# A change to a kernel

A Trainium2 kernel in raw Bass. Each change is traced through the code before it is run; then its result is given, and at the end why.

## The inputs

From the reference program:

~~~python
D_MODEL = 1024
BATCH = 1
SEQ = 256
DEPTH = 2
CHUNK = 64
PLE_DIM = 256
NORM_EPS = 1e-6
A_HEADS = 8
A_KV_HEADS = 2
A_GROUP = A_HEADS // A_KV_HEADS
A_HEAD_DIM = 64
A_WINDOW = 128
A_WINDOW_CHUNKS = A_WINDOW // CHUNK
ROPE_THETA = 10000.0
B_HEADS = 4
B_HEAD_DIM = 128
B_WIDTH = B_HEADS * B_HEAD_DIM
B_CONV = 4
C_WIDTH = 512
C_BLOCKS = 8
C_BLOCK_DIM = C_WIDTH // C_BLOCKS
C_CONV = 4
LRU_C = 8.0
PEER_HEADS = 8
PEER_NKEYS = 128
PEER_EXPERTS = PEER_NKEYS * PEER_NKEYS
PEER_QDIM = 256
PEER_HALF = PEER_QDIM // 2
PEER_TOPK = 16
PEER_TOKEN_BLOCK = 128
A_Q_DIM = A_HEADS * A_HEAD_DIM
A_KV_DIM = A_KV_HEADS * A_HEAD_DIM
IN_SIZES = (A_Q_DIM, A_KV_DIM, A_KV_DIM, 3 * B_WIDTH, B_HEADS, B_HEADS, B_WIDTH, C_WIDTH, C_WIDTH, D_MODEL, D_MODEL, D_MODEL)
IN_COLS = sum(IN_SIZES)
kernel_name = 'hybrid_swa_deltanet_rglru_peer_trunk'
~~~

The reference program's inputs, by name, type and shape:

~~~text
x: float32 [1, 256, 1024]
p: float32 [2, 1, 256, 256]
positions: int32 [1, 256]
norm_mix: float32 [2, 1024]
w_in: float32 [2, 1024, 6920]
attn_sinks: float32 [2, 8]
dn_conv: float32 [2, 4, 1536]
dn_a_log: float32 [2, 4]
dn_dt_bias: float32 [2, 4]
dn_norm: float32 [2, 128]
lru_conv_w: float32 [2, 4, 512]
lru_conv_b: float32 [2, 512]
lru_w_a: float32 [2, 8, 64, 64]
lru_b_a: float32 [2, 512]
lru_w_i: float32 [2, 8, 64, 64]
lru_b_i: float32 [2, 512]
lru_lambda: float32 [2, 512]
w_branch_a: float32 [2, 512, 1024]
w_branch_b: float32 [2, 512, 1024]
w_branch_c: float32 [2, 512, 1024]
w_out: float32 [2, 1024, 1024]
norm_ffn: float32 [2, 1024]
peer_w_q: float32 [2, 1024, 2048]
peer_sub_keys: float32 [2, 8, 2, 128, 128]
peer_u: float32 [2, 16384, 1024]
peer_v: float32 [2, 16384, 1024]
norm_ple: float32 [2, 1024]
ple_w_gate: float32 [2, 1024, 1024]
ple_w_proj: float32 [2, 256, 1024]
norm_final: float32 [1024]
~~~

## The kernel

This version passes the check below. Parts that the changes do not touch are left out, as marked.

~~~python
from contextlib import ExitStack
import numpy as np
import concourse.bass as bass
from concourse import mybir
D_MODEL, SEQ, DEPTH, CHUNK = 1024, 256, 2, 64
A_HEADS, A_KV, A_DH = 8, 2, 64
B_HEADS, B_DH, C_WIDTH = 4, 128, 512
PLE_DIM = 256
HEADS, NKEYS, TOPK = 8, 128, 16
EPS = 1e-6
ROPE_THETA = 10000.0
LRU_C = 8.0
P = 128
KT = D_MODEL // P
MT_ = SEQ // P
RING = 4
HIGHS = 2
STREAM = ([f"bqkv{i}" for i in range(6)] + ["aq0", "aq1", "akv", "cx0", "cx1", "bg0", "lru", "bg1"]
# ... lines 19 to 27 left out
AT = {name: n for n, name in enumerate(STREAM)}
UNIT = {"bqkv": 0, "aq": 12, "ak": 16, "av": 17, "cx": 18, "bg": 22, "cy": 26, "ga": 30, "gb": 38, "gc": 46}
NUNIT = 54
PROJ = [name for name in STREAM[:AT["wa0"]] if name != "lru"]
USE = {name: n + (4 if AT[name] > AT["lru"] else 0) for n, name in enumerate(PROJ)}
# ... lines 33 to 39 left out
MOVING, _at = {}, 0
for _name, _n in [("norm1", 4), ("ya", 2), ("yc", 2), ("ob", 2), ("mix", 4), ("norm2", 4), ("coef", 64), ("norm3", 4)]:
    MOVING[_name] = _at
# ... lines 43 to 48 left out
NCONST = _at
# ... lines 50 to 55 left out
NMIXC = _at
# ... lines 57 to 64 left out
def build_trunk(nc, stream, small_dram, p_dram, x_in, pos_in, const_in, mixc_dram, out):
# ... lines 66 to 70 left out
    ADD, SUB, MUL, MAX = ALU.add, ALU.subtract, ALU.mult, ALU.max
    ctx = ExitStack()
    with ctx:
        start_of = {}
        def sb(name, shape, dt=f32):
            start_of[name] = (nc.sbuf_base + 31) // 32 * 32
            return ctx.enter_context(nc.sbuf_tensor(name, shape, dt))
        def over_(name, shape, dt, under, words=0):
            return nc.alloc_sbuf_tensor_at(name, shape, dt, offset=start_of[under] + 4 * words)
# ... lines 80 to 84 left out
        n_low = over_("n_low", [P, KT, SEQ], f32r, "n")
        n_high = sb("n_high", [P, KT, SEQ], f32r)
        big = sb("big", [P, 32768])
        const = sb("const", [P, NCONST])
        mixc = sb("mixc", [P, NMIXC])
# ... lines 90 to 99 left out
        bank = [ctx.enter_context(nc.psum_tensor(f"bank{i}", [P, 512], f32)) for i in range(8)]
        def c(name):
            a, b = CONST[name] if name in CONST else MIXC[name]
            return (const if name in CONST else mixc)[:, a:b]
# ... lines 104 to 106 left out
        def area(at, *shape):
            size = int(np.prod(shape))
            v = big[:, at:at + size]
            if len(shape) == 2:
                v = v.rearrange("p (a b) -> p a b", a=shape[0])
            elif len(shape) == 3:
                v = v.rearrange("p (a b c) -> p a b c", a=shape[0], b=shape[1])
            return v
        def two(b):
            return bank[b][:, :].rearrange("p (u t) -> p u t", u=2)
        def four(b):
            return bank[b][:, :].rearrange("p (u t) -> p u t", u=4)
        ident, ones, tri = c("ident"), c("ones"), c("tri")
# ... lines 120 to 155 left out
        ob_high = over_("ob_high", [P, 4, SEQ], f32r, "big", G0)
        ob_low = over_("ob_low", [P, 4, SEQ], f32r, "big", G0 + 1024)
        act_h = area(0, NKEYS, SEQ)
        Q0 = 16384
        qt = area(Q0, 16, SEQ)
        sub = area(Q0 + 4096, 2, 2048)
        sub2 = area(Q0 + 8192, 2048)
        cand = area(Q0 + 12288, 2048)
# ... lines 164 to 170 stand in the diff
        halff = area(Q0 + 2304, 2, P)
        picks = picks_[:, :, :].rearrange("p (m k) c -> p m k c", m=2)
        gsum = area(Q0 + 3328, 2, HEADS)
        mx = tiny[:, 0:16].rearrange("p (m a) -> p m a", m=2)
        nmx = tiny[:, 16:32].rearrange("p (m a) -> p m a", m=2)
        den = tiny[:, 32:48].rearrange("p (m a) -> p m a", m=2)
# ... lines 177 to 185 left out
        lrs = tiny[:, 228:232]
        lrn = tiny[:, 232:236]
        rn = tiny[:, 240:256]
        on = tiny[:, 256:264]
        rq = tiny[:, 264:266]
# ... lines 191 to 198 stand in the diff
        PLE_BANKS = (6, 7, 0, 1)
        def sem(name):
            return ctx.enter_context(nc.semaphore(name))
        slot = [sem(f"slot{i}") for i in range(RING)]
        names = """
            ple_in used coef_ready n_ready low_ready x_low sq_added squares sums rms_inv rstd_full
            hot_ready gates_full pj_free wba_low ba_full rot_full l2sq_ready l2_sums alpha_ready g_full
# ... lines 206 to 213 left out
        S = {name: sem(name) for name in names}
        layer_sems = range(slot[0].num, S[names[-1]].num + 1)
        assert len(layer_sems) == RING + len(names)
# ... lines 217 to 231 left out
            def link(self, ins):
                self.n += 1
                ins.then_inc(self.chain, 1)
                self.engine.wait_ge(self.chain, self.n)
# ... lines 236 to 243 left out
        def spread(b):
            for m in range(MT_):
                last = nc.tensor.matmul(bank[b][:, 256 + m * P:256 + (m + 1) * P], rq[:, m:m + 1].to_broadcast([P, P]),
                                        ident, start=True, stop=True)
            return last
        with nc.Block() as block:
            @block.sync
            def _(sync):
# ... lines 252 to 256 left out
                sync.dma_start(mixc[:, :], mixc_dram).then_inc(mixc_in, 16)
# ... lines 258 to 260 left out
            def _(dve):
# ... lines 262 to 286 left out
            def _(pool):
# ... lines 288 to 296 left out
            def _(pe):
# ... lines 298 to 304 left out
            def _(act):
# ... lines 306 to 313 left out
                for unit in range(2):
                    cols = slice(unit * 1024, (unit + 1) * 1024)
                    nc.scalar.activation(high[0][:, cols], ring[0][:, cols], ACT.Copy).then_inc(first["high"], 1)
                act.wait_ge(first["sums"], 1)
                root_of(5).then_inc(first["root"], 1)
        with nc.Fori(0, DEPTH) as layer:
            with nc.Block() as block:
                @block.sync
                def _(sync):
# ... lines 323 to 327 left out
                    with sync.Fori(1, NPAIR // RING) as lap:
                        for i in range(RING):
                            sync.wait_ge(S["used"], (lap - 1) * (2 * RING) + 2 * (i + 1))
                            load(i, layer * NPAIR + lap * RING + i)
                    sync.wait_ge(S["coef_ready"], 2 * GROUPS)
                    sync.dma_start(mixc[:, :], mixc_dram).then_inc(mixc_in, 16)
                    sync.wait_ge(S["n_ready"], 12)
                    sync.dma_start(small[:, :], small_dram[1 - layer]).then_inc(small_in, 16)
                    for i in range(AHEAD):
                        sync.wait_ge(S["used"], 2 * (AT["pg0"] + i + 1))
                        load(i, (1 - layer) * NPAIR + i, ahead[i])
                @block.tensor
                def _(pe):
                    mmul = nc.tensor.matmul
                    def arrived(pair, lap=None):
                        i, k = pair % RING, 16 * (pair // RING + (pair % RING >= AHEAD))
                        pe.wait_ge(slot[i], k if lap is None else lap * 16 + k)
                        return ring[i]
                    def parts(pair, unit, lap=None):
                        k = split_units(pair, unit)
                        if pair:
                            pe.wait_ge(S["low_ready"], k if lap is None else lap * (2 * RING) + k)
                        return high[pair % HIGHS], low[pair % RING]
                    def moving(name, step=None):
                        pe.wait_ge(S["x_low"], MOVING[name] + step + 1)
                    def product(dst, w, at, x_high, x_low, first, final, loose=False):
                        w_high, w_low = w[0][:, at:at + P], w[1][:, at:at + P]
# ... lines 355 to 360 stand in the diff
                        pe.wait_ge(S["squares"], 4 * k + 4)
                        sums_of_squares(b, (6, 7)).then_inc(S["sums"], 1)
                    def norm_spread(k, b):
                        pe.wait_ge(S["rms_inv"], k + 1)
                        spread(b).then_inc(S["rstd_full"], 1)
                    def gates(b, group):
                        pe.wait_ge(S["hot_ready"], group + 1)
                        for k in range(4):
                            for part_ in range(3):
                                last = mmul(bank[6 + b][:, k * HALF:(k + 1) * HALF], hot1[b][:, k, :],
                                            hot2[b][:, k, part_, :], start=part_ == 0, stop=part_ == 2)
                        last.then_inc(S["gates_full"], 1)
                    def project(name, lap=None, fresh=None, base=0, group=None):
                        pair, use = AT[name], USE[name]
                        if use >= 2:
                            pe.wait_ge(S["pj_free"], use - 1 if lap is None else lap * RING + (use - 1))
                        dst = two(base + use % 2)
                        if fresh:
                            w = [parts(pair, u) for u in range(2)]
                            for t in range(KT):
                                if t % 2 == 0:
                                    moving(fresh, t // 2)
                                for u in range(2):
                                    last = product(dst[:, u, :], w[u], (u * KT + t) * P, n_high[:, t, :], n_low[:, t, :],
                                                   not t and not u, t == KT - 1, loose=True)
                            last.then_inc(S["used"], 2)
                            return
                        for u in range(2):
                            if group is not None:
                                gates(u, group + u)
                            w = parts(pair, u, lap)
                            for t in range(KT):
                                last = product(dst[:, u, :], w, (u * KT + t) * P, n_high[:, t, :], n_low[:, t, :],
                                               t == 0, t == KT - 1)
# ... lines 395 to 400 stand in the diff
                    pe.wait_ge(S["wba_low"], 1)
                    for m in range(MT_):
                        for t in range(KT):
                            cols = slice(t * 8, (t + 1) * 8)
                            for k, (x, w) in enumerate(((n_high, wba_high), (n_low, wba_high), (n_high, wba_low))):
                                last = mmul(bank[3][:, m * 8:(m + 1) * 8], x[:, t, m * P:(m + 1) * P], w[:, cols],
# ... lines 407 to 410 left out
                    pe.wait_ge(S["pj_free"], 9)
                    for u in range(5):
                        last = mmul(two(4 + u // 2)[:, u % 2, :], c("rot"), z[:, 12 + u, :], start=True, stop=True)
                    last.then_inc(S["rot_full"], 1)
                    for m in range(MT_):
                        last = nc.tensor.transpose(bank[7][:, m * P:(m + 1) * P], z[:, 17, m * P:(m + 1) * P], ident)
# ... lines 417 to 435 left out
                    for u in range(8):
                        for m in range(MT_):
                            k = 2 * u + m
                            last = mmul(two(4 + u // 2)[:, u % 2, m * P:(m + 1) * P], rn[:, k:k + 1].to_broadcast([P, P]),
                                        ident, start=True, stop=True)
# ... lines 441 to 443 left out
                    for k in range(8):
                        use = USE["lru"] + k // 2
                        if k % 2 == 0:
                            pe.wait_ge(S["pj_free"], use - 1)
# ... lines 448 to 451 left out
                    last.then_inc(S["used"], 2)
                    project("bg1")
                    pe.wait_ge(S["g_dif"], 1)
                    for m in range(MT_):
                        if m:
                            pe.wait_ge(S["qkn_ready"], 1)
                        for hd in range(A_HEADS):
                            half_ = slice(64 * (hd // 4), 64 * (hd // 4) + 64)
# ... lines 460 to 588 left out
                    for q, (name, y) in enumerate((("wa0", "ya"), ("wa1", "ya"), ("wc0", "yc"), ("wc1", "yc"),
# ... lines 590 to 593 left out
                        for u in range(2):
# ... lines 595 to 599 left out
                            last.then_inc(S["used"], 1)
# ... lines 601 to 615 left out
                    for tiles in (range(0, 4), range(4, 8)):
                        for i, b in enumerate((7, 2)):
                            for u in range(2):
                                if not tiles[0]:
                                    wo_parts[i, u] = parts(AT[f"wo{i}"], u)
                                for t in tiles:
                                    if not i and not u and t % 2 == 0:
                                        moving("mix", t // 2)
                                    last = product(two(b)[:, u, :], wo_parts[i, u], (u * KT + t) * P, n_high[:, t, :],
                                                   n_low[:, t, :], t == 0 and not u, t == KT - 1, loose=True)
                                if tiles[0]:
                                    last.then_inc(S["used"], 1)
                    for i, b in ((2, 3), (3, 4)):
                        if i == 2:
                            pe.wait_ge(S["br_read"], 6)
                        for u in range(2):
                            w = parts(AT[f"wo{i}"], u)
                            for t in range(KT):
# ... lines 634 to 641 stand in the diff
                    pe.wait_ge(S["pj_free"], USE["u0"])
                    for m in range(MT_):
                        for hs in range(16):
                            b = 2 + (4 * m + hs // 4) % 6
                            if m and hs == 8:
                                pe.wait_ge(S["sub_ready"], 2)
                            last = mmul(four(b)[:, hs % 4, :], qt[:, hs, m * P:(m + 1) * P],
# ... lines 649 to 651 left out
                    last.then_inc(S["used"], 2)
                    with pe.Fori(0, 7) as lap:
                        for i in range(RING):
# ... lines 655 to 657 left out
                    for m in range(MT_):
                        for k in range(3):
                            last = nc.tensor.transpose(four(6 + m)[:, k, :], picks[:, m, k, :], ident)
# ... lines 661 to 666 left out
                    def values(v, lap=None, first=False, final=False, group=None):
                        pair = AT["v0"] + v
                        k = MOVING["coef"] + v + 1
                        for e in range(2):
                            if group is not None:
                                gates(e, group + e)
                            if not e:
                                pe.wait_ge(S["x_low"], k if lap is None else lap * RING + k)
# ... lines 675 to 680 left out
                            last.then_inc(S["used"], 1)
# ... lines 682 to 691 left out
                    pe.wait_ge(S["x_low"], MOVING["coef"] + 64)
                    last_parts = [parts(AT["v63"], e) for e in range(2)]
                    for t in range(KT):
                        for e in range(2):
                            last = product(two(2 + t // 2)[:, t % 2, :], last_parts[e], (e * KT + t) * P,
                                           n_high[:, 6 + e, :], n_low[:, 6 + e, :], False, e == 1, loose=True)
                        if t % 2 and t < KT - 1:
                            last.then_inc(S["v_full"], 1)
                    last.then_inc(S["used"], 2)
                    w = arrived(AT["pp"])
                    pe.wait_ge(S["ple_in"], 16)
                    for t in range(KT):
# ... lines 704 to 706 left out
                            norm_spread(1, 2)
                        for k in range(2):
                            at = (t * 2 + k) * P
                            last = mmul(two(PLE_BANKS[t // 2])[:, t % 2, :], w[:, at:at + P], ple[:, k, :],
                                        start=k == 0, stop=k == 1)
# ... lines 712 to 718 stand in the diff
                    A = nc.scalar.activation
                    o = Order(act, S["achain"])
                    def used(units, lap=None):
                        act.wait_ge(S["used"], units if lap is None else lap * (2 * RING) + units)
                    def split(pair, unit, lap=None):
                        if pair in WHOLE or pair > NPAIR:
                            return
                        if not unit:
                            i, k = pair % RING, 16 * (pair // RING + (pair % RING >= AHEAD))
# ... lines 728 to 731 left out
                            else:
                                act.wait_ge(slot[i], k if lap is None else lap * 16 + k)
                        if pair >= HIGHS:
                            used(2 * (pair - HIGHS) + unit + 1, lap)
                        cols = slice(unit * 1024, (unit + 1) * 1024)
                        A(high[pair % HIGHS][:, cols], ring[pair % RING][:, cols], ACT.Copy).then_inc(S["high_ready"], 1)
                    def empty(name, out_, func, lap=None, base=0):
# ... lines 739 to 741 left out
                        A(out_, two(base + use % 2), func).then_inc(S["pj_free"], 1)
                        split(pair + HIGHS, 1, lap)
                    def split_moving(dst, src):
                        A(dst, src, ACT.Copy).then_inc(S["x_high"], 1)
# ... lines 746 to 756 left out
                    def square(k, i):
                        act.wait_ge(S["h_new"], 4 * k + i + 1)
                        A(sq[:, 2 * i:2 * i + 2, :], h[:, 2 * i:2 * i + 2, :], ACT.Square).then_inc(S["squares"], 1)
# ... lines 760 to 768 left out
                    def silu(i):
                        act.wait_ge(S["conv_ready"], i + 1)
                        A(cv[:, 2 * i:2 * i + 2, :], cv[:, 2 * i:2 * i + 2, :], ACT.Silu).then_inc(S["silu_ready"], 1)
                    A(wba_high[:, :], s("wba"), ACT.Copy).then_inc(S["wba_split"], 1)
# ... lines 773 to 781 left out
                    A(l2[:, :, :], cv[:, 0:8, :], ACT.Square).then_inc(S["l2sq_ready"], 1)
# ... lines 783 to 787 left out
                    A(nea, s("alog"), ACT.Exp).then_inc(S["sp_exp"], 1)
                    A(se, sa, ACT.Exp, scale=-1.0).then_inc(S["sp_exp"], 1)
                    A(beta, beta, ACT.Exp, scale=-1.0).then_inc(S["sp_exp"], 1)
# ... lines 791 to 796 left out
                    A(rn, bank[2][:, 0:16], ACT.Sqrt, bias=eps[:, :]).then_inc(S["l2_root"], 1)
                    fill("cx1", "bg0")
                    warm(ACT.Sigmoid)
                    for k in range(8):
# ... lines 801 to 804 left out
                        src = two((USE["lru"] + k // 2) % 2)[:, k % 2, :]
                        gate = A((lr if k < 4 else li)[:, k % 4, :], src, ACT.Sigmoid,
                                 bias=s("ba" if k < 4 else "bi")[:, k % 4:k % 4 + 1])
                        if k % 2 == 1:
                            gate.then_inc(S["pj_free"], 1)
# ... lines 810 to 813 left out
                    act.wait_ge(S["pj_free"], USE["bg1"])
                    for k in range(4):
                        A(lt[:, k, :], lr[:, k, :], ACT.Tanh, scale=lrs[:, k:k + 1]).then_inc(S["tanh_ready"], 1)
                    for k in range(4):
                        act.wait_ge(S["tanh_ready"], k + 1)
                        A(lr[:, k, :], lr[:, k, :], ACT.Exp, scale=lrn[:, k:k + 1]).then_inc(S["lru_a"], 1)
                    A(lt[:, :, :], lt[:, :, :], ACT.Sqrt).then_inc(S["lru_sqrt"], 1)
                    warm(ACT.Exp)
                    for m, sc in ((0, sc0), (1, sc1)):
# ... lines 823 to 826 left out
                        A(esink[:, m, :], esink[:, m, :], ACT.Exp).then_inc(S["exps_ready"], 1)
                    A(egs, gs, ACT.Exp).then_inc(S["g_exp"], 1)
# ... lines 829 to 832 left out
                    A(egb[:, 1, :], bank[2][:, :], ACT.Exp).then_inc(S["dec_exp"], 1)
                    fill("ga0", "ga1")
                    act.wait_ge(S["pt_full"], 1)
                    for k, b in enumerate((7, 2)):
                        A(pt0[:, 4 * k:4 * k + 4, :], four(b), ACT.Copy).then_inc(S["pt_ready"], 1)
# ... lines 838 to 843 left out
                    for level in range(1, 6):
                        for m in range(MT_):
                            act.wait_ge(S["x_full"], 2 * level + m + 1)
                            A(xx[:, m, :], bank[3 + m][:, :], ACT.Copy).then_inc(S["x_ready"], 1)
                    fill("gb2")
                    act.wait_ge(S["w_full"], 1)
                    for m, b in enumerate((7, 2)):
                        A(dec[:, m, :], bank[b][:, :], ACT.Copy, scale=-1.0).then_inc(S["w_ready"], 1)
# ... lines 852 to 863 left out
                    A(osq[:, :, :], ob[:, :, :], ACT.Square).then_inc(S["osq_ready"], 1)
# ... lines 865 to 869 left out
                    A(on, bank[2][:, 0:8], ACT.Sqrt, scale=1.0 / B_DH, bias=eps[:, :]).then_inc(S["o_root"], 1)
# ... lines 871 to 881 left out
                    for half_ in range(2):
                        split(wo0 + half_, 0)
                        split(wo0 + half_, 1)
                        act.wait_ge(S["br_read"], 5 + half_)
# ... lines 886 to 901 left out
                    for k in range(8):
                        if k == 4:
                            used(2 * (AT["keys"] + 1))
                        A(sub[:, k // 4, (k % 4) * 512:(k % 4 + 1) * 512], bank[2 + k % 6][:, :], ACT.Copy)\
                            .then_inc(S["sub_ready"], 1)
                        if k == 3:
                            split(AT["u1"], 0)
                            split(AT["u1"], 1)
                    def gelus(laps, done):
                        with act.Fori(0, laps) as lap:
                            for i in range(done, done + RING):
                                empty(f"u{i}", act_h[:, bass.ds(lap * (2 * RING) + 2 * i, 2), :],
                                      ACT.Gelu_apprx_tanh, lap)
                    gelus(6, 0)
                    act.wait_ge(S["exp_in"], 1)
                    A(picks[:, :, 2, :], picks[:, :, 2, :], ACT.Exp).then_inc(S["exp_out"], 1)
                    gelus(2, 24)
                    act.wait_ge(S["picks_ready"], 2)
                    gelus(7, 32)
                    def coefs(i, lap=None):
# ... lines 922 to 935 stand in the diff
                        split(AT["v0"] + i, 0, lap)
                        coefs(i, lap)
                        split(AT["v0"] + i, 1, lap)
                    with act.Fori(0, 7) as lap:
                        for i in range(2, 6):
                            coefs_and_v(i, lap)
                    for i in range(30, 32):
                        coefs_and_v(i)
                    split(AT["v32"], 0)
                    split(AT["v32"], 1)
                    act.wait_ge(S["coef_ready"], 2 * GROUPS)
# ... lines 947 to 968 left out
                def _(pool):
                    TT = nc.gpsimd.tensor_tensor
                    def lower(pair, lap=None):
                        for unit in range(2):
                            k = split_units(pair, unit)
                            pool.wait_ge(S["high_ready"], k if lap is None else lap * (2 * RING) + k)
                            cols = slice(unit * 1024, (unit + 1) * 1024)
                            TT(low[pair % RING][:, cols], ring[pair % RING][:, cols],
                               high[pair % HIGHS][:, cols].bitcast(f32), SUB).then_inc(S["low_ready"], 1)
# ... lines 978 to 989 left out
                def _(dve):
                    V = nc.vector
                    o = Order(dve, S["vchain"])
                    TS, TT, STT = V.tensor_scalar, V.tensor_tensor, V.scalar_tensor_tensor
                    def over(ap, count):
                        return ap.unsqueeze(1).to_broadcast([P, count, ap.shape[1]])
                    def along(ap, count):
                        return ap.unsqueeze(2).to_broadcast([P, ap.shape[1], count])
                    def used(name):
                        dve.wait_ge(S["used"], 2 * (AT[name] + 1))
                    def lower(name, step, dst, src, high_):
                        dve.wait_ge(S["x_high"], MOVING[name] + step + 1)
                        TT(dst, src, high_.bitcast(f32), SUB).then_inc(S["x_low"], 1)
# ... lines 1003 to 1014 left out
                    def invert(k):
                        dve.wait_ge(S["rms_ready"], k + 1)
                        V.reciprocal(rq, rq).then_inc(S["rms_inv"], 1)
# ... lines 1018 to 1040 left out
                    TT(wba_low[:, :], s("wba"), wba_high[:, :].bitcast(f32), SUB).then_inc(S["wba_low"], 1)
                    for i in range(6):
                        dve.wait_ge(S["pj_free"], i + 1)
# ... lines 1044 to 1076 left out
                    TT(qk[:, :, :], qk[:, :, :], ropet[:, :, :], ADD).then_inc(S["roped"], 1)
# ... lines 1078 to 1081 left out
                    for u0 in (0, 2):
                        dve.wait_ge(S["pj_free"], USE["cx0"] + u0 // 2 + 1)
# ... lines 1084 to 1090 left out
                    TT(gs[:, :, 1, :], gs[:, :, 1, :], gs[:, :, 0, :], SUB).then_inc(S["g_dif"], 1)
# ... lines 1092 to 1097 left out
                    for m, (sc, mask, banks) in enumerate(((sc0, "mask0", (2, 3)), (sc1, "mask1", (4, 5, 6, 7)))):
# ... lines 1099 to 1108 left out
                        TT(esink[:, m, :], s("sink"), mx[:, m, :], SUB).then_inc(S["rowmax_ready"], 1)
# ... lines 1110 to 1127 left out
                    dve.wait_ge(S["pj_free"], USE["cy1"] + 1)
# ... lines 1129 to 1142 left out
                    def part(level):
                        mask = c("level")[:, level * P:(level + 1) * P]
                        TT(ct8, lo8, over(mask, 8), MUL).then_inc(S["level_ready"], 1)
# ... lines 1146 to 1151 left out
                    STT(mt8, ct8, -1.0, over(ident, 8), MUL, ADD).then_inc(S["transpose_ready"], 2)
# ... lines 1153 to 1163 left out
                    for m in range(MT_):
                        dve.wait_ge(S["x_full"], m + 1)
                        STT(mm_[:, m, :].rearrange("p (a i) -> p a i", i=P), four(3 + m), -1.0,
                            over(ident, 4), MUL, ADD).then_inc(S["inverse_ready"], 1)
                    part(1)
                    for level in range(1, 6):
# ... lines 1170 to 1172 left out
                        for m, b in enumerate((7, 2)):
                            dve.wait_ge(S["p_full"], 2 * level - 1 + m)
                            if level < 5:
                                TT(mm_[:, m, :], mm_[:, m, :], bank[5 + m][:, :], SUB).then_inc(S["inverse_ready"], 1)
                            TT(mt[:, m, :], mt[:, m, :], bank[b][:, :], SUB).then_inc(S["transpose_ready"], 1)
# ... lines 1178 to 1185 left out
                    for ch in range(SEQ // CHUNK):
# ... lines 1187 to 1189 left out
                        V.tensor_copy(vn[rows, :], bank[3 + ch % 2][rows, :]).then_inc(S["vn_ready"], 1)
# ... lines 1191 to 1207 left out
                    for q, (name, g0) in enumerate((("wa0", 30), ("wa1", 34), ("wc0", 46), ("wc1", 50),
                                                    ("wb0", 38), ("wb1", 42))):
                        used(name)
                        for k in range(2):
                            t = 4 * (q % 2) + 2 * k
                            gate = z[:, g0 + 2 * k:g0 + 2 * k + 2, :]
                            src = two(3 + 2 * (q % 2) + k)
# ... lines 1215 to 1223 left out
                        if not q:
                            dve.wait_ge(S["o_root"], 1)
                            V.reciprocal(on, on).then_inc(S["o_inv"], 1)
# ... lines 1227 to 1238 left out
                    for i, bk in enumerate((7, 2, 3, 4)):
                        used(f"wo{i}")
                        TT(h[:, 2 * i:2 * i + 2, :], h[:, 2 * i:2 * i + 2, :], two(bk), ADD).then_inc(S["h_new"], 1)
# ... lines 1242 to 1246 left out
                    def best16(values, rest, top, index):
                        all_ = range(len(values))
                        for k in all_:
                            last = V.max(top[k][:, 0:8], values[k])
                        o.link(last)
                        for k in all_:
                            V.max_index(index[k][:, 0:8], top[k][:, 0:8], values[k])
                            last = V.match_replace(rest[k], top[k][:, 0:8], values[k], -3.4028235e38)
                        o.link(last)
                        for k in all_:
                            last = V.max(top[k][:, 8:16], rest[k])
                        o.link(last)
                        for k in all_:
                            last = V.max_index(index[k][:, 8:16], top[k][:, 8:16], rest[k])
                        o.link(last)
# ... lines 1262 to 1280 stand in the diff
                            else:
                                o.link(TS(half[:, m, :], besti[:, m, :], 15, None, ALU.bitwise_and))
                            o.link(V.tensor_copy(halff[:, m, :], half[:, m, :]))
                            flat = cand.rearrange("p (k c) -> p k c", c=TOPK)
                            o.link(TT(flat, along(halff[:, m, :], TOPK), over(iota16, P), ALU.is_equal))
                            o.link(TT(pairs, pairs, keys_[:, :, side, :].unsqueeze(2).to_broadcast(shape4), MUL))
                            o.link(V.tensor_reduce(picks[:, m, side, :], flat, AX, ADD))
                        bests = best[:, m, :].rearrange("p (h k) -> p h k", k=TOPK)
                        gate = picks[:, m, 2, :].rearrange("p (h k) -> p h k", k=TOPK)
                        last = TT(gate, bests, bests[:, :, 0:1].to_broadcast([P, HEADS, TOPK]), SUB)
# ... lines 1291 to 1294 left out
                    for m in range(MT_):
                        gate = picks[:, m, 2, :].rearrange("p (h k) -> p h k", k=TOPK)
                        o.link(V.tensor_reduce(gsum[:, m, :], gate, AX, ADD))
                        o.link(V.reciprocal(gsum[:, m, :], gsum[:, m, :]))
                        TT(gate, gate, along(gsum[:, m, :], TOPK), MUL).then_inc(S["picks_ready"], 1)
                    dve.wait_ge(S["tr_full"], 1)
                    for m in range(MT_):
                        last = V.tensor_copy(route[:, :, m * P:(m + 1) * P], four(6 + m)[:, 0:3, :])
                    last.then_inc(S["route_ready"], 1)
                    dve.wait_ge(S["route_ready"], 1)
                    rest = route[:, 2, :]
                    for k in range(3):
                        o.link(V.tensor_copy(gate3[:, :, k], rest))
# ... lines 1308 to 1323 stand in the diff
                        acts = by_token[:, bass.ds(token, 4), half_ * HALF:(half_ + 1) * HALF]
                        TT(acts, bank[6 + b][:, 0:4 * HALF].rearrange("p (k j) -> p k j", k=4), acts, MUL)\
                            .then_inc(S["coef_ready"], 1)
                    for b in range(2):
                        hot(b, 0, b, 4 * b)
                    dve.wait_ge(S["pj_free"], USE["u32"])
                    with dve.Fori(0, GROUPS // 2 - 1) as it:
                        for b in range(2):
                            coefficients(b, 0, it * 2 + b, it * 8 + 4 * b)
                            hot(b, 0, it * 2 + (2 + b), it * 8 + (8 + 4 * b))
                    for b in range(2):
# ... lines 1335 to 1346 stand in the diff
                    with dve.Fori(0, 7) as lap:
                        for i in range(4):
                            for b in range(2):
                                g = 2 * i + b
                                coefficients(b, 1, lap * 8 + (GROUPS + g), lap * 32 + 4 * g)
                                hot(b, 1, lap * 8 + (GROUPS + g + 2), lap * 32 + (4 * g + 8))
                            coef_low(i + 2, lap)
                    for i in range(4):
                        for b in range(2):
                            g = 56 + 2 * i + b
                            coefficients(b, 1, GROUPS + g, 4 * g)
                            if g + 2 < GROUPS:
                                hot(b, 1, GROUPS + g + 2, 4 * g + 8)
                        if i < 2:
                            coef_low(30 + i)
                    for i in range(32, 34):
                        coef_low(i)
                    with dve.Fori(0, 7) as lap:
                        for i in range(34, 38):
                            coef_low(i, lap)
                    for i in range(62, 64):
                        coef_low(i)
                    for i in range(4):
                        if i < 3:
                            dve.wait_ge(S["v_full"], i + 1)
                        else:
                            used("v63")
                        TT(h[:, 2 * i:2 * i + 2, :], h[:, 2 * i:2 * i + 2, :], two(2 + i), ADD).then_inc(S["h_new"], 1)
# ... lines 1375 to 1379 left out
                    used("pp")
                    for i in range(4):
                        dve.wait_ge(S["pj_free"], USE["pg0"] + i + 1)
# ... lines 1383 to 1390 left out
        with nc.Block() as block:
            @block.vector
            def _(dve):
# ... lines 1394 to 1398 left out
            def _(sync):
                for half_ in range(2):
                    sync.wait_ge(S["n_ready"], 4 * half_ + 4)
# ... lines 1402 to 1406 left out
def constants():
# ... lines 1408 to 1411 left out
    out, mixc = np.zeros((P, NCONST), f), np.zeros((P, NMIXC), f)
# ... lines 1413 to 1441 left out
def lay_out(x, p, positions, norm_mix, w_in, attn_sinks, dn_conv, dn_a_log, dn_dt_bias, dn_norm, lru_conv_w,
# ... lines 1443 to 1445 left out
    const, mixc = constants()
# ... lines 1447 to 1514 left out
~~~

## The check

Each version is built for the chip and then run in the instruction-level simulator with its race detector on. The run must end, and the outputs must be finite and agree with the reference within bounds. A version can fail by a data race, a semaphore race, a deadlock, NaN or inf, wrong values, a read of memory that it has not written, or a refusal by the build. The simulator fills memory that was never written with NaN and refuses most reads of bytes that still belong to an earlier tile.

## Change 1, to the kernel above

~~~diff
--- before.py
+++ after.py
@@ -164,7 +164,6 @@
         cand2 = area(Q0 + 14336, 2048)
         tops = area(Q0, 2, 256)
         topi = big[:, Q0 + 512:Q0 + 1024].bitcast(u32).rearrange("p (m k) -> p m k", m=2)
-        topf = area(Q0 + 1024, 2, 256)
         best = area(Q0 + 1536, 2, P)
         besti = big[:, Q0 + 1792:Q0 + 2048].bitcast(u32).rearrange("p (m k) -> p m k", m=2)
         half = big[:, Q0 + 2048:Q0 + 2304].bitcast(u32).rearrange("p (m k) -> p m k", m=2)
@@ -191,8 +190,9 @@
         warm_ = tiny[:, 319:320]
         HALF = NKEYS // 2
         GROUPS = SEQ // 4
+        iota_ps = bank[6][:, 256:256 + P]
+        key2 = bank[7][:, 256:512].rearrange("p (k j) -> p k j", k=4)
         hot1 = [over_(f"hot1_{b}", [P, 4, P], bf16, "mixc", b * 768) for b in range(2)]
-        key2 = [over_(f"key2_{b}", [P, 4, HALF], bf16, "mixc", b * 768 + 256) for b in range(2)]
         hot2 = [over_(f"hot2_{b}", [P, 4, 3, HALF], bf16, "mixc", b * 768 + 384) for b in range(2)]
         gate3 = over_("gate3", [P, SEQ, 3], bf16, "picks")
         assert 2 * 768 <= NMIXC
@@ -355,6 +355,9 @@
                         mmul(dst, w_high, x_high, start=first, stop=False, skip_group_check=loose)
                         mmul(dst, w_high, x_low, start=False, stop=False, skip_group_check=loose)
                         return mmul(dst, w_low, x_high, start=False, stop=final, skip_group_check=loose)
+                    def keep_clock(count, b):
+                        for _ in range(count):
+                            mmul(bank[b][:, 0:P], ident, ident, start=True, stop=True)
                     def norm_sums(k, b):
                         pe.wait_ge(S["sq_added"], k + 1)
                         sums_of_squares(b, (0,))
@@ -395,6 +398,7 @@
                             last.then_inc(S["used"], 1)
                     def heads(m):
                         return [(hd, slice(hd * P, (hd + 1) * P)) for hd in range(B_HEADS)]
+                    keep_clock(12, 6)
                     project("bqkv0", fresh="norm1")
                     for i in range(1, 6):
                         project(f"bqkv{i}")
@@ -634,8 +638,11 @@
                                 last = product(two(b)[:, u, :], w, (u * KT + t) * P, n_high[:, t, :], n_low[:, t, :],
                                                t == 0, t == KT - 1)
                             last.then_inc(S["used"], 1)
+                    keep_clock(4, 5)
                     norm_sums(0, 6)
+                    keep_clock(3, 5)
                     norm_spread(0, 6)
+                    keep_clock(9, 5)
                     for i in range(8):
                         project(f"wq{i}", fresh=None if i else "norm2")
                     w = arrived(AT["keys"])
@@ -712,7 +719,9 @@
                     last.then_inc(S["used"], 2)
                     for i in range(4):
                         project(f"pg{i}", fresh=None if i else "norm3", base=3)
+                    keep_clock(9, 2)
                     norm_sums(2, 5)
+                    keep_clock(4, 2)
                     norm_spread(2, 5)
                 @block.scalar
                 def _(act):
@@ -922,14 +931,16 @@
                         src = act_h[:, 2 * i:2 * i + 2, :] if lap is None else \
                             act_h[:, bass.ds(lap * (2 * RING) + 2 * i, 2), :]
                         at = 2 * (i % 4)
+                        A(two(i % 2), src, ACT.Copy)
                         split_moving(n_high[:, at:at + 2, :], src)
                     for i in range(60, 63):
                         empty(f"u{i}", act_h[:, 2 * i:2 * i + 2, :], ACT.Gelu_apprx_tanh)
                     split(AT["v1"], 0)
+                    used(2 * AT["v0"])
+                    A(act_h[:, 126:128, :], two(USE["u63"] % 2), ACT.Gelu_apprx_tanh).then_inc(S["pj_free"], 1)
                     act.wait_ge(S["coef_ready"], GROUPS)
-                    used(2 * AT["v0"])
+                    act.wait_ge(S["pj_free"], USE["pg0"])
                     coefs(0)
-                    A(act_h[:, 126:128, :], two(USE["u63"] % 2), ACT.Gelu_apprx_tanh).then_inc(S["pj_free"], 1)
                     split(AT["v1"], 1)
                     coefs(1)
                     def coefs_and_v(i, lap=None):
@@ -1262,19 +1273,22 @@
                     def cut(x, size, count):
                         return [x[:, k * size:(k + 1) * size] for k in range(count)]
                     dve.wait_ge(S["sub_ready"], 8)
-                    iota16 = c("iota")[:, 0:TOPK]
+                    tops_ps, topf_ps, iota16 = bank[2][:, 0:256], bank[2][:, 256:512], bank[3][:, 0:TOPK]
+                    V.tensor_copy(iota16, c("iota")[:, 0:TOPK])
                     shape4 = [P, HEADS, TOPK, TOPK]
                     for m in range(MT_):
                         best16(cut(sub[:, m, :], P, 16), cut(sub2, P, 16),
                                cut(tops[:, m, :], TOPK, 16), cut(topi[:, m, :], TOPK, 16))
-                        V.tensor_copy(topf[:, m, :], topi[:, m, :])
+                        V.tensor_copy(topf_ps, topi[:, m, :])
+                        o.link(V.tensor_copy(tops_ps, tops[:, m, :]))
                         sides = tops[:, m, :].rearrange("p (h s k) -> p h s k", s=2, k=TOPK)
+                        sides_ps = tops_ps.rearrange("p (h s k) -> p h s k", s=2, k=TOPK)
                         pairs = cand.rearrange("p (h a b) -> p h a b", a=TOPK, b=TOPK)
                         o.link(TT(pairs, sides[:, :, 0, :].unsqueeze(3).to_broadcast(shape4),
-                                  sides[:, :, 1, :].unsqueeze(2).to_broadcast(shape4), ADD))
+                                  sides_ps[:, :, 1, :].unsqueeze(2).to_broadcast(shape4), ADD))
                         best16(cut(cand, 256, HEADS), cut(cand2, 256, HEADS),
                                cut(best[:, m, :], TOPK, HEADS), cut(besti[:, m, :], TOPK, HEADS))
-                        keys_ = topf[:, m, :].rearrange("p (h s k) -> p h s k", s=2, k=TOPK)
+                        keys_ = topf_ps.rearrange("p (h s k) -> p h s k", s=2, k=TOPK)
                         for side in range(2):
                             if side == 0:
                                 o.link(TS(half[:, m, :], besti[:, m, :], 4, None, ALU.logical_shift_right))
@@ -1308,16 +1322,18 @@
                         if k < 2:
                             o.link(TT(rest, rest, gate3[:, :, k], SUB))
                     by_token = act_h[:, :, :].rearrange("p j t -> p t j")
-                    iota = c("iota")
+                    o.link(V.tensor_copy(iota_ps, c("iota")))
                     def key(k, token, count):
                         return route[:, k, bass.ds(token, 4)].unsqueeze(2).to_broadcast([P, 4, count])
                     def hot(b, half_, group, token):
-                        TT(key2[b][:, :, :], key(1, token, HALF), over(iota[:, half_ * HALF:(half_ + 1) * HALF], 4),
+                        if not isinstance(group, int) or group:
+                            dve.wait_ge(S["hot_ready"], group)
+                        TT(key2, key(1, token, HALF), over(iota_ps[:, half_ * HALF:(half_ + 1) * HALF], 4),
                            ALU.is_equal).then_inc(S["ones_ready"], 1)
-                        TT(hot1[b][:, :, :], key(0, token, P), over(iota, 4), ALU.is_equal)
+                        TT(hot1[b][:, :, :], key(0, token, P), over(iota_ps, 4), ALU.is_equal)
                         dve.wait_ge(S["ones_ready"], group + 1)
                         shape = [P, 4, 3, HALF]
-                        TT(hot2[b][:, :, :, :], key2[b][:, :, :].unsqueeze(2).to_broadcast(shape),
+                        TT(hot2[b][:, :, :, :], key2.unsqueeze(2).to_broadcast(shape),
                            gate3[:, bass.ds(token, 4), :].unsqueeze(3).to_broadcast(shape), MUL)                            .then_inc(S["hot_ready"], 1)
                     def coefficients(b, half_, group, token):
                         dve.wait_ge(S["gates_full"], group + 1)
@@ -1335,12 +1351,10 @@
                         coefficients(b, 0, GROUPS - 2 + b, SEQ - 8 + 4 * b)
                         hot(b, 1, GROUPS + b, 4 * b)
                     def coef_low(i, lap=None):
-                        src = act_h[:, 2 * i:2 * i + 2, :] if lap is None else \
-                            act_h[:, bass.ds(lap * (2 * RING) + 2 * i, 2), :]
                         t = slice(2 * (i % 4), 2 * (i % 4) + 2)
                         k = MOVING["coef"] + i + 1
                         dve.wait_ge(S["x_high"], k if lap is None else lap * RING + k)
-                        TT(n_low[:, t, :], src, n_high[:, t, :].bitcast(f32), SUB).then_inc(S["x_low"], 1)
+                        TT(n_low[:, t, :], two(i % 2), n_high[:, t, :].bitcast(f32), SUB).then_inc(S["x_low"], 1)
                     for i in range(2):
                         coef_low(i)
                     dve.wait_ge(S["pj_free"], USE["pg0"])
~~~

### Trace

1. The hunks, in order.
- `topf` in SBUF is removed.
- `iota_ps` becomes `bank[6][:, 256:384]`. `key2` becomes one fp32 buffer, `bank[7][:, 256:512]`, in place of two bf16 SBUF buffers.
- `keep_clock` is added: matmuls of `ident` into `bank[b][:, 0:128]`, with no wait and no increment.
- It is called on bank 6 before `bqkv0`, on bank 5 around norm 0, and on bank 2 around norm 2.
- ScalarE `coefs` gains `A(two(i % 2), src, ACT.Copy)` into banks 0 and 1. The `u63` gelu moves before `coef_ready`, and a `pj_free` wait is added.
- VectorE top-k: `tops_ps` and `topf_ps` go to bank 2, `iota16` to bank 3.
- `hot` reads `iota_ps`, writes `key2` in PSUM, and gains a `hot_ready` wait.
- `coef_low` reads `two(i % 2)` in place of `act_h`.

2. Operand legality. `HALF` is 64, so `key2` is [128, 4, 64] fp32, 256 columns, which fits 256:512. All new PSUM writes are fp32. The Trainium skill's "PSUM — Partial Sum Buffer" allows a VectorE instruction one tensor input from PSUM.
- The `key2` compare reads `route` and `iota_ps`. `route` is filled by copies out of `four(6 + m)`; its definition is left out.
- The `hot2` product reads `key2` (PSUM) and `gate3` (SBUF).
- The `pairs` sum reads `sides` (SBUF) and `sides_ps`.
- `coef_low` reads a bank and `n_high`.
Each printed case has one PSUM input, so nothing here points to a refusal.

3. Banks 6 and 7 in the coefficient phase. `gates(b, group)` writes `bank[6 + b][:, k*64:(k+1)*64]`, columns 0:256, after `hot_ready >= group + 1`. Even groups use bank 6 and odd groups bank 7. `iota_ps` and `key2` lie at columns 256 and up, so the bytes are disjoint. `start` clears written-bits, not data, so the iota values survive. Are the accesses to the same bank ordered?

4. The first trips. VectorE runs `hot(0, 0, 0, 0)`, whose last instruction raises `hot_ready` to 1. `hot(1, 0, 1, 4)` then waits `hot_ready >= 1` and at once writes `key2` (bank 7), reading `iota_ps` in bank 6. It then writes `hot1[1]`, again reading bank 6. TensorE's `gates(0, 0)` waits for the same `hot_ready >= 1` and writes bank 6 with twelve matmuls. `hot(1, …)` has no `gates_full` wait, and `gates(0, 0)` does not wait for `hot_ready >= 2`. So TensorE writes bank 6 while VectorE reads bank 6, on all 128 partitions, with no semaphore between them.

5. A middle trip, `it = 10`. `coefficients(0, 0, 20, …)` waits `gates_full >= 21`. `hot(0, 0, 22, …)` follows, after `hot_ready >= 22`. It writes `key2` in bank 7 and later reads it. TensorE's `gates(1, 21)` needs only `hot_ready >= 22` and writes bank 7. VectorE first waits `gates_full >= 22` in the next `coefficients`. Bank 7 is therefore shared unordered. In the same way, `hot(1, 0, 23, …)` reads bank 6 against `gates(0, 22)`. The last groups of the second half repeat this until `g + 2 < GROUPS` stops `hot` at group 127. The same skill page states that two engines on one bank and quadrant collide even at disjoint columns, raising an error and giving wrong reads. The printed waits inside `gates` and `hot` are the handshake, and they leave a PSUM bank conflict in every group.

6. VectorE ordering around `key2`. The single buffer is rewritten by group g after the `hot2` product of group g-1 read it. That product raises `hot_ready` to g, and the new wait `hot_ready >= group` covers it. Group 0 skips the wait and has no earlier `hot2` product in its layer; the `route` copy for `m = 1`, which reads columns 256:384 of bank 7, is covered by `route_ready >= 1`. The write-then-read is covered by `ones_ready >= group + 1`. `iota_ps` is written under `o.link`. It overwrites columns 256:384 of bank 6, which is `four(6)[:, 2, :]`, read by the `route` copies. `route_ready >= 1` precedes it and closes that.

7. Top-k on banks 2 and 3. VectorE waits `sub_ready >= 8`, the eighth ScalarE copy out of `bank[2 + k % 6]`, so all reads of banks 2 to 7 are done. The `u` projections use `base=0` by default, banks 0 and 1. `iota16` and `topf_ps` are unlinked, but the linked `tops_ps` copy follows them on the same queue before any reader. For `m = 1` the earlier readers were all linked. No fault appears here.

8. Banks 0 and 1 in `coefs`. `USE["pg0"]` equals `USE["u63"] + 1`, assuming the `v` pairs and `pp` are not in `USE`; its entries for `u` and `pg` are built on lines left out. The added wait then orders `coefs(0)` after the `u63` gelu. The copy into `two(i % 2)` has no increment. The following `split_moving` raises `x_high`, on which `coef_low(i)` waits. Is the rewrite ordered? `coefs(i + 2)` overwrites the bank that `coef_low(i)` reads. In `coefs_and_v(2)`, `split(v2, 0)` waits for `used` of `v0` unit 0, and `values(0)` waits on `x_low` from `coef_low(0)`. That chain closes the pattern for the printed loop. The handling from `v32` on is left out.

9. `keep_clock`.
- Bank 5 after `wo3`: the last reads are the `wb1` products, `two(5 + k)` for `q = 5`. TensorE waits `br_read >= 6` before `wo2`. The increments of `br_read` are left out.
- Bank 2 after `pg3`: `h_new` reads `two(2)` after `v_full >= 1`, and `norm_spread(1, 2)` writes its upper half for norm 3. The `pg0` projection waits on `moving("norm3")` through step 3, which follows those reads by dataflow.
- Bank 6 at layer start: it was last a `PLE_BANKS` bank. Its readers and the prologue's use are left out.
None of these can be shown to fail from the printed lines.

10. Weighing. The new waits are met by earlier increments, so a deadlock is not expected. Operands look legal. Steps 4 and 5 give unordered TensorE writes and VectorE accesses to banks 6 and 7 in every group, on every schedule. The bytes are disjoint, so a detector that tracked bytes only would let this through. The check names bank conflicts, so the forecast is a data race, first between `gates(0, 0)` and `hot(1, 0, 1, 4)` on bank 6 unless an unseen `keep_clock` conflict comes earlier.

Verdict before the run: it fails with a data race (chance of passing: 33 in 100).

### Result

The version failed with a data race.

~~~text
PsumBankConflict: PSUM bank conflict (core 0): PE WRITE(bank6) and the earlier DVE READ(bank6) both use PSUM bank 6, partitions 0-31, and nothing orders them: the earlier instruction is DVE instruction #571 and engine PE is only synchronized with DVE instructions through #569.
Prior Instruction I-7383 : DVE TensorTensor out=[dt.bfloat16@hot1_1_57_set:[[512, 128], [1, 512]]] in=[dt.float32@route_set+4:[[768, 128], [1, 4], [0, 128]], dt.float32@bank6_set+256:[[512, 128], [0, 4], [1, 128]]] op=AluOpType.is_equal 
Current Instruction I-3629 :  PE Matmult wait:S[hot_ready]>=R[PE_tmp_3626] out=[dt.float32@bank6_set:[[512, 128], [1, 64]]] in=[dt.bfloat16@hot2_0_58_set:[[768, 128], [1, 64]], dt.bfloat16@hot1_0_56_set:[[512, 128], [1, 128]]] start_tensor_calc=True stop_tensor_calc=False tile_size=(128, 128) tile_position=(0, 0) 
~~~

## Trying a fix

Steps 4 and 5 found this fault. DVE #571 is the `hot1[1]` compare reading `iota_ps` in bank 6; PE I-3629 is a `gates` matmul on that bank, synchronized only through #569. A repair can have `hot` await all earlier `gates`, covering `key2` in bank 7 too.

~~~diff
--- before.py
+++ after.py
@@ -1329,4 +1329,5 @@
                         if not isinstance(group, int) or group:
                             dve.wait_ge(S["hot_ready"], group)
+                            dve.wait_ge(S["gates_full"], group)
                         TT(key2, key(1, token, HALF), over(iota_ps[:, half_ * HALF:(half_ + 1) * HALF], 4),
                            ALU.is_equal).then_inc(S["ones_ready"], 1)
~~~

During `hot` of group g, gates g-1 have finished and gates g still wait for `hot_ready >= g + 1`, so banks 6 and 7 belong to VectorE. The new risk is a deadlock: group 65 now needs gates 64 before `coef_low(0)`. In `values` the gates precede the `x_low` wait, so this likely holds, though the calls are left out. A hidden conflict of `keep_clock(9, 2)` or the copies into banks 0 and 1 remains possible. Chance of passing: 77 in 100.

The patched version passed the check.

The run confirms that waiting for `gates_full >= group` removes the reported conflict, and no deadlock appeared; the patched version was not run on a chip. The patch cures the fault: `hot` uses both banks 6 and 7, so each earlier group of `gates` has to finish first. It gives up the overlap of `hot` with the preceding group's gate matmuls. The deadlock forecast guessed at left-out calls of `values`, and said so. The printed lines show no further place to mend.

## Why change 1 failed

The rule comes from the Trainium skill, "PSUM — Partial Sum Buffer": two engines on one bank and quadrant collide even at disjoint columns. On the chip such an overlap in time raises `PSUM_COLLISION` and the reads can be wrong; near the edge of the overlap they can be wrong even without the error. Before the change iota and `key2` lay in SBUF, so `hot` touched no PSUM bank.

The trace in hindsight. Steps 4 and 5 decided it and hold. One sentence of step 10 is false: the printed check lists data races but does not name bank conflicts. The result settles step 10's doubt: the detector tracks banks, not only bytes. It also shows that the build accepted the operands of step 2, and that no `keep_clock` conflict was reported earlier; the patched version keeps those calls. The `key2` conflict in bank 7 (step 5) was not reported by itself; the added wait covers it as well. Steps 8 and 9 rested on left-out lines. Step 8's alternating banks and step 9's calls stand in the patched version, which passed.

To carry over. When a change moves a VectorE operand from SBUF into spare columns of a PSUM bank, list every other engine's access to that bank in the same 32-partition quadrants during the operand's life, and find what orders each pair, be it one semaphore or a chain of them. Disjoint columns in one quadrant give no protection.
